# A change to a kernel

A Trainium2 kernel in Tile. Each change is traced through the code before it is run; then its result is given, and at the end why.

## The inputs

From the reference program:

~~~python
D_MODEL = 1024
BATCH = 1
SEQ = 256
DEPTH = 1
DEC_BATCH = 1
DEC_SEQ = 256
PAST_LEN = 128
HEAD_DIM = 64
N_HEADS_A = 8
N_KV_A = 2
WIN_A = 128
DILATED_GROUPS = ((128, 1), (512, 4), (2048, 16))
HB_PER_GROUP = 4
N_HEADS_B = HB_PER_GROUP * len(DILATED_GROUPS)
N_HEADS_M = 4
HEAD_DIM_M = 128
N_MEM = 256
D_FF = 4 * D_MODEL
NUM_BUCKETS = 32
MAX_DIST = 1024
N_BIAS_HEADS = N_HEADS_A + N_HEADS_B
EPS = 1e-6
NEG = -1e30
W_A = N_HEADS_A * HEAD_DIM
W_KV_A = N_KV_A * HEAD_DIM
W_B = N_HEADS_B * HEAD_DIM
W_B_OUT = HB_PER_GROUP * HEAD_DIM
W_M = N_HEADS_M * HEAD_DIM_M
IN_SPLITS = (W_A, W_KV_A, W_KV_A, W_B, W_B, W_B, W_M, D_MODEL, D_MODEL, D_MODEL)
N_IN = sum(IN_SPLITS)
kernel_name = "hybrid_gated_local_dilated_memory_encoder"
_drawn_inputs = setup_inputs
def setup_inputs(seed: int = 0) -> dict:
    key = jax.random.key(seed)
    ks = jax.random.split(key, 20)
    f32 = jnp.float32
    def dense(k, shape):
        return jax.random.normal(k, shape, f32) * (shape[-2] ** -0.5)
    def gain(k, shape):
        return 1.0 + 0.1 * jax.random.normal(k, shape, f32)
    return {
        "x_prompt": jax.random.normal(ks[0], (BATCH, SEQ, D_MODEL), f32),
        "x_sample": jax.random.normal(ks[1], (DEC_BATCH, DEC_SEQ, D_MODEL), f32),
        "mem_prompt": jax.random.normal(ks[2], (BATCH, N_MEM, D_MODEL), f32),
        "mem_sample": jax.random.normal(ks[3], (DEC_BATCH, N_MEM, D_MODEL), f32),
        "rel_bias": 0.5 * jax.random.normal(ks[4], (NUM_BUCKETS, N_BIAS_HEADS), f32),
        "norm1_g": gain(ks[5], (DEPTH, D_MODEL)),
        "w_in": dense(ks[6], (DEPTH, D_MODEL, N_IN)),
        "mem_norm_g": gain(ks[7], (DEPTH, D_MODEL)),
        "w_mem_kv": dense(ks[8], (DEPTH, D_MODEL, 2 * W_M)),
        "sink_logit": 0.5 * jax.random.normal(ks[9], (DEPTH, N_HEADS_A), f32),
        "w_branch_a": dense(ks[10], (DEPTH, W_A, D_MODEL)),
        "w_branch_b": dense(ks[11], (DEPTH, W_B_OUT, D_MODEL)),
        "w_branch_m": dense(ks[12], (DEPTH, W_M, D_MODEL)),
        "w_out": dense(ks[13], (DEPTH, D_MODEL, D_MODEL)),
        "norm2_g": gain(ks[14], (DEPTH, D_MODEL)),
        "w_up": dense(ks[15], (DEPTH, D_MODEL, D_FF)),
        "w_down": dense(ks[16], (DEPTH, D_FF, D_MODEL)),
        "final_norm_g": gain(ks[17], (D_MODEL,)),
    }
def setup_inputs(seed=0):
    import zlib
    import numpy as np
    out = dict(_drawn_inputs(seed))
    spreads = {}
    factors = {'mem_norm_g': 6.249, 'sink_logit': 42.251, 'rel_bias': 3.676}
    for name, (base, spread) in spreads.items():
        noise = np.random.default_rng([zlib.crc32(name.encode()), seed]).standard_normal(out[name].shape)
        drawn = base * np.exp(spread * noise) if base else spread * noise
        out[name] = __import__('jax').numpy.asarray(drawn.astype(out[name].dtype))
    for name, factor in factors.items():
        out[name] = (out[name] * factor).astype(out[name].dtype)
    return out
~~~

## The kernel

This version passes the check below.

~~~python
import math
from contextlib import ExitStack
import numpy as np
import concourse.bass as bass
import concourse.tile as tile
from concourse import mybir
from concourse._compat import with_exitstack
F32 = mybir.dt.float32
F32R = mybir.dt.float32r
AF = mybir.ActivationFunctionType
ALU = mybir.AluOpType
AX = mybir.AxisListType
P = 128
D = 1024
KD = D // P
T = 512
NT = T // P
S = 256
EPS = 1e-6
NEG = -1e30
DIL = 4
NH_A, NH_B = 8, 4
NPH = 2 * DIL - 1
PH = 128
HD, HD_M = 64, 128
def _t5_bucket(rel):
    half = 16
    ret = (rel > 0).astype(np.int32) * half
    n = np.abs(rel)
    max_exact = half // 2
    large = max_exact + (np.log(np.maximum(n, 1) / max_exact) / np.log(1024 / max_exact)
                         * (half - max_exact)).astype(np.int32)
    large = np.minimum(large, half - 1)
    return (ret + np.where(n < max_exact, n, large)).astype(np.int32)
def _constants():
    n = np.arange(PH) - 63
    off = DIL * n[None, :] + np.arange(NPH)[:, None] - (DIL - 1)
    oh = np.zeros((36, NPH, PH), np.float32)
    b = _t5_bucket(off)
    for i in range(32):
        oh[i] = b == i
    oh[32] = np.abs(off) > 128
    oh[33] = np.abs(off) > 64
    oh[34] = 0.0
    oh[35] = off % 16 != 0
    neg = np.zeros((4, 20), np.float32)
    for kind, (h0, n) in enumerate(((0, 8), (8, 4), (12, 4), (16, 4))):
        neg[kind, h0:h0 + n] = NEG
    return oh, neg
class InOrder:
    def __init__(self, tc, engine):
        self.tc, self.engine = tc, engine
    def __getattr__(self, name):
        method = getattr(self.engine, name)
        def call(*args, **kw):
            return self.tc.keep_in_program_order(method(*args, **kw))
        return call
@with_exitstack
def encoder_kernel(ctx: ExitStack, tc: tile.TileContext, a: dict, out: bass.AP):
    nc = tc.nc
    V, A, E = (InOrder(tc, e) for e in (nc.vector, nc.scalar, nc.tensor))
    G, SP = nc.gpsimd, nc.sync
    sb = ctx.enter_context(tc.tile_pool(name="sb", bufs=1))
    ps = ctx.enter_context(tc.tile_pool(name="ps", bufs=8, space=bass.MemoryType.PSUM))
    dr = ctx.enter_context(tc.tile_pool(name="dr", bufs=1, space=bass.MemoryType.DRAM))
    cnt = [0]
    def nm(s):
        cnt[0] += 1
        return f"{s}{cnt[0]}"
    def s4(s="s"):
        return sb.tile([P, 2, T], F32R, tag="s4", name=nm(s), bufs=20)
    def h2(s="h", dt=F32):
        return sb.tile([P, T], dt, tag="h2", name=nm(s), bufs=20)
    def bank(s="ps"):
        return ps.tile([P, 512], F32, tag="ps", name=nm(s))
    def const(s, shape, dt=F32):
        return sb.tile(shape, dt, name=s, tag=s, bufs=1)
    def small(s, n, bufs=6):
        return sb.tile([P, n], F32, tag=s, name=nm(s), bufs=bufs)
    def f(x):
        return x.bitcast(F32)
    def wide(s):
        return sb.tile([P, 512], F32, tag="bias", name=nm(s), bufs=3, padded_shape=[P, 768])
    PHS = ((0, 4), (4, NPH))
    oh = [wide("oh") for _ in PHS]
    ones = const("ones", [P, P])
    V.memset(ones, 1.0)
    gains = const("gains", [P, 3, KD])
    SP.dma_start(gains, a["gains"])
    ident = const("ident", [P, P])
    tab = const("tab", [36, 20])
    sink = const("sink", [P, NH_A])
    mhalf = const("mhalf", [P, NT])
    V.memset(mhalf, -0.5)
    def load_consts():
        SP.dma_start(ident, a["ident"])
        SP.dma_start(tab[0:32], a["rel_bias"])
        SP.dma_start(tab[32:36], a["neg"])
        SP.dma_start(sink, bass.AP(tensor=a["sink"].tensor, offset=a["sink"].offset, ap=[[0, P], [1, NH_A]]))
        for (f0, f1), o in zip(PHS, oh):
            SP.dma_start(o[0:36, :(f1 - f0) * PH], a["onehot"][:, f0 * PH:f1 * PH])
    p = bank("warm")
    for i in range(12):
        E.matmul(p[:, :P], ones, ones, start=True, stop=True)
    units = []
    def unit(fn, *srcs):
        units.append((fn, srcs))
    def raw_tile():
        return sb.tile([P, 1024], F32, tag="raw", name=nm("raw"), bufs=2)
    def w_tile():
        return sb.tile([P, 1024], F32R, tag="w", name=nm("w"), bufs=10)
    sub = [V]
    def halves(raw, hi, lo, c):
        A.activation(hi[:, c], raw[:, c], AF.Copy)
        sub[0].tensor_tensor(lo[:, c], raw[:, c], f(hi[:, c]), op=ALU.subtract)
    def chunk(src, n=1024):
        raw, hi, lo = raw_tile(), w_tile(), w_tile()
        SP.dma_start(raw[:, :n], src)
        halves(raw, hi, lo, slice(0, n))
        return hi, lo
    ahead = [1]
    def run():
        need = [(i, s) for i, (_, srcs) in enumerate(units) for s in srcs]
        got, at = [[] for _ in units], 0
        done = 0
        for i, (fn, srcs) in enumerate(units):
            done += len(srcs)
            for fetch in (True, False):
                while at < min(len(need), done + (0 if fetch else ahead[0])):
                    u, s = need[at]
                    got[u].append(chunk(*s))
                    at += 1
                if fetch:
                    fn(*got[i])
    def mm3(o, wh, wl, xh, xl, first, last):
        E.matmul(o, wh, xh, start=first, stop=False)
        E.matmul(o, wh, xl, start=False, stop=False)
        E.matmul(o, wl, xh, start=False, stop=last)
    def fm(w, X, o):
        n = len(X)
        for k in range(n):
            c = slice(k * P, (k + 1) * P)
            mm3(o, w[0][:, c], w[1][:, c], X[k][:, 0], X[k][:, 1], k == 0, k == n - 1)
    def tm(X, srcs, n, after):
        kk = KD // len(srcs)
        banks = []
        def step(w, i, ts=range(NT)):
            if i == 0:
                banks.extend(bank() for _ in range(NT))
            for t in ts:
                for j in range(kk):
                    k = i * kk + j
                    c = slice(t * P, (t + 1) * P)
                    wc = slice(j * n, (j + 1) * n)
                    mm3(banks[t][:, :n], X[k][:, 0, c], X[k][:, 1, c], w[0][:, wc], w[1][:, wc],
                        k == 0, k == KD - 1)
                if i == len(srcs) - 1:
                    after(t, banks[t][:, :n])
        return [(lambda w, ts=range(NT), i=i: step(w, i, ts), (src, kk * n)) for i, src in enumerate(srcs)]
    def two(src, hi, lo, scale=None):
        A.activation(hi, src, AF.Copy, scale=1.0 if scale is None else scale)
        if scale is None:
            V.tensor_tensor(lo, src, f(hi), op=ALU.subtract)
        else:
            V.scalar_tensor_tensor(lo, src, scale, f(hi), op0=ALU.mult, op1=ALU.subtract)
    def square(accs, r, k, keep=False):
        q = h2("sq") if keep else r
        A.activation(q, r, AF.Square)
        if k < 2:
            accs.append(q)
        else:
            (G, V)[k % 2].tensor_tensor(accs[k % 2], accs[k % 2], q, op=ALU.add)
    def rstd_of(accs, name):
        p = bank()
        for t in range(NT):
            for i in range(2):
                E.matmul(p[:, t:t + 1], accs[i][:, t * P:(t + 1) * P], ones[:, 0:1], start=(i == 0), stop=(i == 1))
        ms = const(name + "ms", [P, NT])
        V.tensor_scalar(ms, p[:, :NT], 1.0 / D, EPS, op0=ALU.mult, op1=ALU.add)
        rp = const(name + "rp", [P, NT])
        G.tensor_tensor(rp, ms, mhalf, op=ALU.pow)
        dg = h2(name + "d")
        V.tensor_tensor(dg.rearrange("p (t c) -> p t c", c=P),
                        ident.unsqueeze(1).to_broadcast([P, NT, P]),
                        rp.unsqueeze(2).to_broadcast([P, NT, P]), op=ALU.mult)
        return rp, dg
    def rows_of(dg):
        p = bank()
        E.matmul(p, ones, dg, start=True, stop=True)
        rf = h2("rf")
        A.activation(rf, p, AF.Copy)
        return rf
    XM, RM, RX, X = [], [], [], []
    MK, MV, mr, pk, xs = [], [], [], [], []
    later = []
    def mem_load(*ks):
        for k in ks:
            r = h2("mr")
            SP.dma_start(r, a["memT"][:, k])
            RM.append(r)
    def mem_split(*ks):
        for k in ks:
            x = s4("m")
            A.activation(x[:, 0], RM[k], AF.Copy, scale=gains[:, 1, k:k + 1])
            V.scalar_tensor_tensor(x[:, 1], RM[k], gains[:, 1, k:k + 1], f(x[:, 0]), op0=ALU.mult,
                                   op1=ALU.subtract)
            XM.append(x)
    def mem_k(w, i, j):
        k = 2 * i + j
        if k == 0:
            pk.extend(bank() for _ in range(4))
        x = XM[k]
        if k == 0:
            for n, (i, xi) in enumerate(((0, 0), (1, 0), (0, 1))):
                for h in range(4):
                    E.matmul(pk[h], w[i][:, h * P:(h + 1) * P], x[:, xi], start=(n == 0), stop=False)
            return
        for h in range(4):
            c = slice(j * 512 + h * P, j * 512 + (h + 1) * P)
            mm3(pk[h], w[0][:, c], w[1][:, c], x[:, 0], x[:, 1], k == 0, k == KD - 1)
    def x_load(*ks):
        for k in ks:
            r = h2("xr")
            SP.dma_start(r, a["xT"][:, k])
            RX.append(r)
    def mem_start():
        msq = []
        ws = [(raw_tile() if i < 2 else sb.tile([P, 1024], F32, tag="s4", name=nm("raw"), bufs=20),
               w_tile(), w_tile()) for i in range(3)]
        two = (slice(0, 512), slice(512, 1024))
        both = slice(0, 1024)
        def w_load(i, cs=(both,)):
            for c in cs:
                (SP if i else A).dma_start(ws[i][0][:, c], a["w_mem"][i][:, c])
        w_load(0, two)
        mem_load(0, 1, 2, 3)
        w_load(1)
        mem_load(4, 5)
        w_load(2)
        mem_load(6, 7)
        load_consts()
        x_load(0, 1, 2, 3)
        for k in range(2):
            halves(*ws[0], two[k])
            mem_split(k)
            mem_k(ws[0][1:], 0, k)
        mem_split(2, 3)
        halves(*ws[1], both)
        ws.append((raw_tile(), w_tile(), w_tile()))
        w_load(3)
        x_load(4, 5, 6, 7)
        mem_k(ws[1][1:], 1, 0)
        mem_k(ws[1][1:], 1, 1)
        mem_split(4, 5)
        halves(*ws[2], both)
        for k in range(4):
            square(msq, RM[k], k)
        mem_k(ws[2][1:], 2, 0)
        mem_k(ws[2][1:], 2, 1)
        mem_split(6, 7)
        for k in range(4, KD):
            square(msq, RM[k], k)
        halves(*ws[3], both)
        mem_k(ws[3][1:], 3, 0)
        rp, dg = rstd_of(msq, "m")
        return ws[3], rp, dg
    def mem_last(w, rp, dg):
        mem_k(w[1:], 3, 1)
        mr.extend((rp, rows_of(dg)))
    st = []
    unit(lambda: st.extend(mem_start()))
    unit(lambda: mem_last(*st))
    def mem_keys():
        for h in range(4):
            m = h2("mk")
            V.tensor_tensor(m, pk[h], mr[1], op=ALU.mult)
            MK.append(m)
    def mem_keys_split():
        for h in range(4):
            x = s4("mk")
            two(MK[h], x[:, 0], x[:, 1])
            MK[h] = x
    unit(mem_keys)
    def mem_v(t, p):
        m = s4("mv")
        two(p, m[:, 0], m[:, 1], mr[0][:, t:t + 1])
        MV.append(m)
    vu = tm(XM, [a["w_mem"][4 + i] for i in range(4)], 512, lambda t, p: later.append(lambda: mem_v(t, p)))
    def x_rows():
        xs.append(rows_of(xs[2][1]))
    def x_split(*ks):
        for k in ks:
            if k < KD:
                r = RX[k]
                V.scalar_tensor_tensor(r, r, gains[:, 0, k:k + 1], xs[3], op0=ALU.mult, op1=ALU.mult)
            if k:
                r, x = RX[k - 1], s4("x")
                A.activation(x[:, 0], r, AF.Copy)
                V.tensor_tensor(x[:, 1], r, f(x[:, 0]), op=ALU.subtract)
                X.append(x)
    def x_squares():
        for k in range(KD):
            square(xs, RX[k], k, True)
    unit(x_squares)
    unit(*vu[0])
    scr = dr.tile([20, NPH, 64, PH], F32, name="scr")
    def tables():
        for (f0, f1), o in zip(PHS, oh):
            w = (f1 - f0) * PH
            p = bank()
            E.matmul(p[0:20, :w], tab, o[0:36, :w], start=True, stop=True)
            ts = wide("tb")
            V.tensor_copy(ts[0:20, :w], p[0:20, :w])
            tbs.append(ts)
    tbs = []
    def spread():
        for (f0, f1), ts in zip(PHS, tbs):
            for ph in range(f0, f1):
                n = 20 if ph == NPH // 2 else 12
                c = slice((ph - f0) * PH, (ph - f0 + 1) * PH)
                G.dma_start(scr[0:n, ph], ts[0:n, c].unsqueeze(1).to_broadcast([n, 64, PH]))
    unit(tables)
    unit(lambda: xs.append(rstd_of(xs, "x")))
    held = []
    unit(lambda w: (held.append(w), vu[1][0](w, (0, 1))), vu[1][1])
    unit(spread)
    unit(x_rows)
    unit(lambda: x_split(0, 1))
    unit(lambda: vu[1][0](held[0], (2, 3)))
    unit(lambda: x_split(2, 3, 4))
    unit(lambda: ahead.__setitem__(0, 2))
    unit(*vu[2])
    unit(lambda: x_split(5, 6, 7, 8))
    unit(*vu[3])
    def bias_rows(dst, h, hstep, nh, ph, nph):
        copy = 64 * PH
        src = bass.AP(tensor=scr.tensor, offset=scr.offset + (h * NPH + ph) * copy + 63,
                      ap=[[PH - 1, 64], [hstep * NPH * copy, nh], [copy, nph], [1, 64]])
        SP.dma_start(dst.rearrange("p h (r j) -> p h r j", j=64), src)
    def sm_tile():
        return sb.tile([P, 2, 384], F32, tag="sp", name=nm("sp"), bufs=3)
    def bias_tile():
        return sb.tile([P, 2, 384], F32, tag="bias", name=nm("bias"), bufs=3)
    biases = []
    def fetch_bias(h, dilated):
        bt = bias_tile()
        for rq in range(4):
            i, rl = divmod(rq, 2)
            ro = slice(rl * 64, (rl + 1) * 64)
            bias_rows(bt[ro, i:i + 1, :S], 8 * dilated + h, 1, 1, 3 - rq, 4)
            if dilated:
                bias_rows(bt[ro, i:i + 1, S:].rearrange("p i (g k) -> p (i g) k", g=2), 12 + h, 4, 2, 3, 1)
        biases.append(bt)
    def exps(s, src, w, st, scale=1.0):
        for i in range(2):
            A.activation(s[:, i, :w], src(i), AF.Exp, bias=st[:, i:i + 1], scale=scale,
                         accum_out=st[:, 2 + i:3 + i])
    def norm(s, w, st):
        V.reciprocal(st[:, 6:8], st[:, 2:4])
        G.tensor_tensor(s[:, :, :w], s[:, :, :w], st[:, 6:8].unsqueeze(2).to_broadcast([P, 2, w]), op=ALU.mult)
    def turn(s, k0, n):
        b = bank("tp")
        for k in range(n):
            for i in range(2):
                E.transpose(b[:, (2 * k + i) * P:(2 * k + i + 1) * P], s[:, i, (k0 + k) * P:(k0 + k + 1) * P],
                            ident)
        return b
    OM, OA, OB = [None] * 4, [None] * 4, [None] * 2
    q_m, q_a, k_a, VA, VB, V12, QB = {}, {}, {}, [], [], {}, {}
    HALF = (slice(0, 64), slice(64, 128))
    def att_m(h, b):
        r = {}
        def s0():
            q = q_m[h]
            p = bank("sc").rearrange("p (i k) -> p i k", i=2)
            for i in range(2):
                c, k = slice(b * S + i * P, b * S + (i + 1) * P), slice(b * S, (b + 1) * S)
                mm3(p[:, i], q[:, 0, c], q[:, 1, c], MK[h][:, 0, k], MK[h][:, 1, k], True, True)
            s, st = sm_tile(), small("st", 8)
            sc = HD_M ** -0.5
            V.tensor_reduce(st[:, 4:6], p, axis=AX.X, op=ALU.max)
            V.tensor_scalar(st[:, 0:2], st[:, 4:6], -sc, None, op0=ALU.mult)
            exps(s, lambda i: p[:, i], S, st, sc)
            r["s"], r["norm"] = s, lambda: norm(s, S, st)
        def s1():
            r["t"] = turn_two(r["s"])
        def s2():
            o = bank("o")
            for k in range(2):
                v, c, t = MV[2 * b + k], slice(h * P, (h + 1) * P), r["t"][:, :, k * S:(k + 1) * S]
                mm3(o[:, :S], v[:, 0, c], v[:, 1, c], t[:, 0], t[:, 1], k == 0, k == 1)
            if b == 0:
                OM[h] = s4("om")
            c = slice(b * S, (b + 1) * S)
            two(o[:, :S], OM[h][:, 0, c], OM[h][:, 1, c])
        return s0, lambda: r["norm"](), s1, s2
    def split_q(p, scale):
        QQ = s4("qq")
        for e in range(2):
            A.activation(QQ[HALF[e], e], p[HALF[e]], AF.Copy, scale=scale)
        for e in range(2):
            u, l = HALF[e], HALF[1 - e]
            V.scalar_tensor_tensor(QQ[l, e], p[u], scale, f(QQ[u, e]), op0=ALU.mult, op1=ALU.subtract)
        return QQ
    def split_k(p):
        KK, KL = s4("kk"), h2("kl", F32R)
        for e in range(2):
            for d in range(2):
                A.activation(KK[HALF[d], e], p[HALF[e]], AF.Copy)
        for e in range(2):
            V.tensor_tensor(KL[HALF[e]], p[HALF[e]], f(KK[HALF[e], e]), op=ALU.subtract)
        return KK, KL
    def scores(o, QQ, KKL, e, b, i):
        KK, KL = KKL
        c = slice(b * S + i * P, b * S + (i + 1) * P)
        k = slice(b * S, (b + 1) * S)
        E.matmul(o, QQ[:, e, c], KK[:, e, k], start=True, stop=False)
        E.matmul(o, QQ[HALF[e], e, c], KL[HALF[e], k], start=False, stop=True)
    def turn_two(s):
        t = sb.tile([P, 2, 512], F32R, tag="pT", name=nm("pT"), bufs=2)
        two(turn(s, 0, 2), t[:, 0], t[:, 1])
        return t
    def values(o, v, t, k, last):
        for n in range(2):
            E.matmul(o, v[k], t[:, n, k * S:(k + 1) * S], start=(k == n == 0), stop=last and n == 1)
    def head_out(o, r, O, e, b):
        if b == 0:
            r["sum"] = h2("sum")
        x = h2("lo")
        A.activation(x[HALF[0], :S], o[HALF[1], :S], AF.Copy)
        V.tensor_tensor(r["sum"][HALF[e], b * S:(b + 1) * S], o[HALF[0], :S], x[HALF[0], :S], op=ALU.add)
        if b:
            h = r["sum"][HALF[e]]
            G.tensor_copy(O[HALF[e], 0], h)
            G.tensor_tensor(O[HALF[e], 1], h, f(O[HALF[e], 0]), op=ALU.subtract)
    def att_a(j, e):
        both = {}
        h = j + 4 * e
        def one(b):
            r = {}
            def s0():
                if b == 0:
                    both["bias"] = biases.pop(0)
                p = bank("sc").rearrange("p (i k) -> p i k", i=2)
                s, st = sm_tile(), small("st", 8)
                for i in range(2):
                    scores(p[:, i], q_a[j], k_a[0], e, b, i)
                for i in range(2):
                    V.tensor_tensor_reduce(s[:, i, :S], p[:, i], both["bias"][:, i, :S], scale=1.0,
                                           scalar=sink[:, h:h + 1], op0=ALU.add, op1=ALU.max,
                                           accum_out=st[:, 4 + i:5 + i])
                V.tensor_scalar(st[:, 0:2], st[:, 4:6], -1.0, None, op0=ALU.mult)
                exps(s, lambda i: s[:, i, :S], S, st)
                A.activation(st[:, 4:6], st[:, 0:2], AF.Exp, bias=sink[:, h:h + 1])
                V.tensor_tensor(st[:, 2:4], st[:, 2:4], st[:, 4:6], op=ALU.add)
                r["s"], r["norm"] = s, lambda: norm(s, S, st)
            def s1():
                r["t"] = turn_two(r["s"])
            def s2():
                o = bank("o")
                for k in range(2):
                    values(o[:, :S], [VA[2 * b + i][:, e] for i in range(2)], r["t"], k, k == 1)
                if OA[j] is None:
                    OA[j] = s4("oa")
                head_out(o, both, OA[j], e, b)
            return s0, lambda: r["norm"](), s1, s2
        return [one(b) for b in range(2)]
    def att_b(j, e):
        both = {}
        h = 2 * j + e
        pr = HALF[e]
        def one(b):
            r = {}
            def s0():
                if b == 0:
                    both["bias"] = biases.pop(0)
                s, st = sm_tile(), small("st", 8)
                for i in range(2):
                    p = bank("sc")
                    scores(p[:, :S], QB[j, 0, 0], QB[j, 0, 1], e, b, i)
                    for rl in range(2):
                        c = slice(b * S + i * P + rl * 64, b * S + i * P + rl * 64 + 64)
                        for g in range(2):
                            E.matmul(p[HALF[rl], S + g * 64:S + (g + 1) * 64],
                                     QB[j, 1 + g, 0][pr, c], QB[j, 1 + g, 1][pr, c], start=True, stop=True)
                    V.tensor_tensor_reduce(s[:, i], p[:, :384], both["bias"][:, i], scale=1.0, scalar=NEG,
                                           op0=ALU.add, op1=ALU.max, accum_out=st[:, 4 + i:5 + i])
                V.tensor_scalar(st[:, 0:2], st[:, 4:6], -1.0, None, op0=ALU.mult)
                exps(s, lambda i: s[:, i], 384, st)
                r["s"], r["norm"] = s, lambda: norm(s, 384, st)
            def s1():
                r["t"] = turn_two(r["s"])
                r["t2"] = h2("pT")
                V.tensor_copy(r["t2"][:, :S], turn(r["s"], 2, 1)[:, :S])
            def s2():
                o = bank("o")
                v = [VB[2 * b + k][:, h] for k in range(2)]
                values(o[:, :S], v, r["t"], 0, False)
                for rk in range(4):
                    c = slice(rk * 64, (rk + 1) * 64)
                    E.matmul(o[HALF[0], c], V12[b, rk][:, h * 64:(h + 1) * 64], r["t2"][:, c], start=False,
                             stop=False)
                values(o[:, :S], v, r["t"], 1, True)
                if OB[j] is None:
                    OB[j] = s4("ob")
                head_out(o, both, OB[j], e, b)
            return s0, lambda: r["norm"](), s1, s2
        return [one(b) for b in range(2)]
    def flush(n=2):
        for fn in later[:n]:
            fn()
        del later[:n]
    def proj(src, use):
        def go(w):
            p = bank()
            fm(w, X, p)
            later.append(lambda: use(p))
        return go, (src,)
    QS = HD ** -0.5
    def put(d, k, scale=1.0):
        def use(p):
            d[k] = h2("q")
            A.activation(d[k], p, AF.Copy, scale=scale)
        return use
    def put_split(d, k, how, *args):
        return lambda p: d.__setitem__(k, how(p, *args))
    def split_m(p):
        x = s4("qm")
        two(p, x[:, 0], x[:, 1])
        return x
    P_m = [proj(a["w_qm"][h], put_split(q_m, h, split_m)) for h in range(4)]
    P_a = [proj(a["w_a"][j], put_split(q_a, j, split_q, QS)) for j in range(4)]
    P_ka = proj(a["w_a"][4], put_split(k_a, 0, split_k))
    P_b = []
    for j in range(2):
        P_b += [proj(a["w_b"][6 * j], put_split(QB, (j, 0, 0), split_q, QS)),
                proj(a["w_b"][6 * j + 1], put_split(QB, (j, 0, 1), split_k))]
        P_b += [proj(a["w_b"][6 * j + 2 * g + n], put(QB, (j, g, n), 1.0 if n else QS))
                for g in (1, 2) for n in range(2)]
    GM = {}
    P_gm = [proj(a["w_g"][ff, 2], put(GM, ff)) for ff in range(KD)]
    def put_v1(t, p):
        if t % 2 == 0:
            va = h2("va", F32R)
            VA.extend(va.rearrange("p (t e n) -> p t e n", t=2, e=2)[:, i] for i in range(2))
        vb = h2("vb", F32R).rearrange("p (h n) -> p h n", h=4)
        VB.append(vb)
        for v, src, n in ((VA[t], p[:, :P], 2), (vb, p[:, P:384], 4)):
            two(src.rearrange("p (h n) -> p h n", h=n), v[:, :, :64], v[:, :, 64:])
    def put_v12(t, p):
        b, i = divmod(t, 2)
        for rl in range(2):
            v = sb.tile([P, S], F32, tag="v12", name=nm("v12"), bufs=8)
            A.activation(v[HALF[0]], p[HALF[rl], :S], AF.Copy)
            V.tensor_copy(v[HALF[1]], p[HALF[rl], S:])
            V12[b, 2 * i + rl] = v
    def delayed(put):
        return lambda t, p: later.append(lambda: put(t, p))
    P_v1 = tm(X, [a["w_v1"][i] for i in range(4)], 384, delayed(put_v1))
    P_v2 = tm(X, [a["w_v2"][i] for i in range(4)], 512, delayed(put_v12))
    att = ([att_m(h, b) for h in range(4) for b in range(2)]
           + [u for j in range(4) for e in range(2) for u in att_a(j, e)]
           + [u for j in range(2) for e in range(2) for u in att_b(j, e)])
    fill = (P_m[1:2] + [P_ka] + P_m[2:3] + P_a[0:1] + P_m[3:4] + P_v1
            + P_a[1:2] + P_v2 + P_a[2:3] + P_b[0:3] + P_a[3:4] + P_b[3:9]
            + P_b[9:12] + P_gm)
    wanted = [(j + 4 * e, 0) for j in range(4) for e in range(2)] + [(h, 1) for h in range(4)]
    unit(lambda: flush(9))
    unit(mem_keys_split)
    unit(lambda: ahead.__setitem__(0, 3))
    unit(lambda: sub.__setitem__(0, G))
    unit(*P_m[0])
    unit(flush)
    unit(*fill.pop(0))
    for n in range(len(att) + 3):
        if n % 2 == 0 and n >= 4 and wanted:
            unit(lambda hd=wanted.pop(0): fetch_bias(*hd))
        for stage, lag in ((3, 3), (1, 1), (2, 2), (0, 0)):
            if 0 <= n - lag < len(att):
                unit(att[n - lag][stage])
        unit(flush)
        if fill:
            unit(*fill.pop(0))
    unit(lambda: flush(9))
    unit(lambda: sub.__setitem__(0, V))
    while fill:
        unit(*fill.pop(0))
        unit(flush)
    MG, wb, sg = [], [], {}
    def gate(w, ff, br):
        p = bank()
        fm(w, X, p)
        g = h2("g")
        A.activation(g, p, AF.Sigmoid)
        sg[ff, br] = g
    def branches(w, *more):
        ff = len(MG)
        if more:
            wb[:] = more
        A.activation(GM[ff], GM[ff], AF.Sigmoid)
        sg[ff, 2] = GM[ff]
        c0 = (ff % 4) * 256
        parts = ((w[0][:, :512], w[1][:, :512], OA), (wb[0][0][:, c0:c0 + 256], wb[0][1][:, c0:c0 + 256], OB),
                 (w[0][:, 512:], w[1][:, 512:], OM))
        for br, (wh, wl, O) in enumerate(parts):
            p = bank()
            fm((wh, wl), O, p)
            V.tensor_tensor(sg[ff, br], p, sg[ff, br], op=ALU.mult)
        eng = V if ff == KD - 1 else G
        eng.tensor_tensor(sg[ff, 0], sg[ff, 0], sg[ff, 1], op=ALU.add)
        eng.tensor_tensor(sg[ff, 0], sg[ff, 0], sg[ff, 2], op=ALU.add)
        MG.append(sg[ff, 0])
    M = []
    def merge(*ks):
        for k in ks:
            x = s4("mg")
            A.activation(x[:, 0], MG[k], AF.Copy)
            (V, G)[k % 2 if k < KD - 1 else 0].tensor_tensor(x[:, 1], MG[k], f(x[:, 0]), op=ALU.subtract)
            M.append(x)
    for ff in range(KD):
        for br in range(2):
            unit(lambda w, ff=ff, br=br: gate(w, ff, br), (a["w_g"][ff, br],))
        if ff == KD - 1:
            unit(lambda: merge(*range(KD - 1)))
        unit(branches, (a["w_bam"][ff],), *([(a["w_bb"][ff // 4],)] if ff % 4 == 0 else []))
    unit(lambda: merge(KD - 1))
    X1, H = [], []
    def out_proj(w):
        ff = len(H)
        r = h2("xr")
        A.dma_start(r, a["xT"][:, ff])
        p = bank()
        fm(w, M, p)
        V.tensor_tensor(r, p, r, op=ALU.add)
        X1.append(r)
        x = s4("h")
        A.activation(x[:, 0], r, AF.Copy, scale=gains[:, 2, ff:ff + 1])
        V.scalar_tensor_tensor(x[:, 1], r, gains[:, 2, ff:ff + 1], f(x[:, 0]), op0=ALU.mult,
                               op1=ALU.subtract)
        H.append(x)
    for ff in range(KD):
        unit(out_proj, (a["w_o"][ff],))
    acc = {}
    ss = const("ss", [P, NT, 2])
    rr = const("rr", [P, NT])
    def turn_x1(t, hh):
        b = bank("tp")
        for i in range(4):
            E.transpose(b[:, i * P:(i + 1) * P], X1[4 * hh + i][:, t * P:(t + 1) * P], ident)
        acc[t, hh] = h2("acc")
        A.activation(acc[t, hh], b, AF.Copy)
        A.activation(wide("junk"), b, AF.Square, accum_out=ss[:, t, hh:hh + 1])
    def inv_ms():
        V.tensor_tensor(rr, ss[:, :, 0], ss[:, :, 1], op=ALU.add)
        V.tensor_scalar(rr, rr, 1.0 / D, EPS, op0=ALU.mult, op1=ALU.add)
        V.reciprocal(rr, rr)
    U = {}
    def up(w, qq, ff):
        p = bank()
        fm(w, H, p)
        r = h2("r")
        A.activation(r, p, AF.Relu)
        V.tensor_tensor(r, r, r, op=ALU.mult)
        u = s4("u")
        A.activation(u[:, 0], r, AF.Copy)
        V.tensor_tensor(u[:, 1], r, f(u[:, 0]), op=ALU.subtract)
        U.setdefault(qq, []).append(u)
    gf = []
    fs = const("fs", [P, NT, 3])
    fr = const("fr", [P, NT])
    def load_gf():
        for hh in range(2):
            g = wide("gf")
            A.dma_start(g, bass.AP(tensor=a["gf"].tensor, offset=a["gf"].offset + hh * T, ap=[[0, P], [1, T]]))
            gf.append(g)
    def add_down(t, hh, p, last=False):
        y = acc[t, hh]
        V.scalar_tensor_tensor(y, p, rr[:, t:t + 1], y, op0=ALU.mult, op1=ALU.add)
        if last:
            A.activation(wide("junk"), y, AF.Square, accum_out=fs[:, t, 0:1])
            V.tensor_tensor(y, y, gf[hh], op=ALU.mult)
    def final(t, c, n):
        r = fr[:, t:t + 1]
        V.tensor_reduce(r, fs[:, t, :n], axis=AX.X, op=ALU.add)
        V.tensor_scalar(r, r, 1.0 / D, EPS, op0=ALU.mult, op1=ALU.add)
        G.tensor_tensor(r, r, mhalf[:, 0:1], op=ALU.pow)
        V.tensor_tensor(acc[t, 1][:, c], acc[t, 1][:, c], gf[1][:, c], op=ALU.mult)
        A.activation(acc[t, 0], acc[t, 0], AF.Copy, scale=r)
        V.tensor_scalar(acc[t, 1], acc[t, 1], r, None, op0=ALU.mult)
        for hh in range(2):
            (A, SP)[hh].dma_start(out[t * P:(t + 1) * P, hh * 512:(hh + 1) * 512], acc[t, hh])
    def last_down(*ws):
        flush(NT)
        Uq = U[3]
        for t in range(NT):
            c = slice(t * P, (t + 1) * P)
            cols = ((0, 512),) if t < NT - 1 else ((0, 256), (256, 512))
            for part, (n0, n1) in enumerate(cols):
                p = bank()[:, :n1 - n0]
                for k in range(KD):
                    wh, wl = ws[k // 2]
                    w = slice((k % 2) * 512 + n0, (k % 2) * 512 + n1)
                    mm3(p, Uq[k][:, 0, c], Uq[k][:, 1, c], wh[:, w], wl[:, w], k == 0, k == KD - 1)
                y = acc[t, 1][:, n0:n1]
                V.scalar_tensor_tensor(y, p, rr[:, t:t + 1], y, op0=ALU.mult, op1=ALU.add)
                A.activation(wide("junk")[:, n0:n1], y, AF.Square, accum_out=fs[:, t, 1 + part:2 + part])
                if n1 < 512:
                    V.tensor_tensor(y, y, gf[1][:, n0:n1], op=ALU.mult)
            final(t, slice(n0, n1), 1 + len(cols))
    for qq in range(4):
        for ff in range(KD):
            unit(lambda w, qq=qq, ff=ff: up(w, qq, ff), (a["w_up"][8 * qq + ff],))
            if qq == 0:
                unit(lambda ff=ff: turn_x1(ff // 2, ff % 2))
        if qq == 0:
            unit(inv_ms)
            unit(load_gf)
        uq = U.setdefault(qq, [])
        if qq == 3:
            unit(lambda: ahead.__setitem__(0, 4))
        for hh in range(2):
            srcs = [a["w_dn"][qq, hh, i] for i in range(4)]
            if qq == 3 and hh:
                unit(last_down, *[(s,) for s in srcs])
            else:
                def after(t, p, hh=hh, qq=qq):
                    if qq < 3:
                        add_down(t, hh, p)
                    else:
                        later.append(lambda: add_down(t, hh, p, True))
                for u in tm(uq, srcs, 512, after):
                    unit(*u)
    run()
def _tokens(x):
    return x.reshape(S // DIL, DIL, D).transpose(1, 0, 2).reshape(S, D)
def _cols(w, n):
    return w.reshape(KD, P, n, P).transpose(2, 1, 0, 3).reshape(n, P, KD * P)
def _rows(w):
    return w.reshape(4, 2, P, -1).transpose(0, 2, 1, 3).reshape(4, P, -1)
def _layout(i):
    w = i["w_in"][0]
    at = np.cumsum([0, 512, 128, 128, 768, 768, 768, 512, 1024, 1024, 1024])
    qa, ka, va, qb, kb, vb, qm, ga, gb, gm = (w[:, at[n]:at[n + 1]] for n in range(10))
    o = {}
    x = np.concatenate([_tokens(i["x_prompt"]), _tokens(i["x_sample"])])
    o["xT"] = x.T.reshape(KD, P, T).transpose(1, 0, 2)
    m = np.concatenate([i["mem_prompt"][0], i["mem_sample"][0]])
    o["memT"] = m.T.reshape(KD, P, T).transpose(1, 0, 2)
    o["gains"] = np.stack([i["norm1_g"][0], i["mem_norm_g"][0], i["norm2_g"][0]]).reshape(3, KD, P).transpose(2, 0, 1)
    o["gf"] = i["final_norm_g"].reshape(1, D)
    o["sink"] = i["sink_logit"].reshape(1, NH_A)
    o["rel_bias"] = i["rel_bias"]
    o["ident"] = np.eye(P, dtype=np.float32)
    oh, neg = _constants()
    o["onehot"] = oh.reshape(36, NPH * PH)
    o["neg"] = neg
    wm = i["w_mem_kv"][0]
    o["w_mem"] = np.concatenate([_rows(wm[:, :512]), _rows(wm[:, 512:])])
    o["w_qm"] = _cols(qm, 4)
    qap = qa.reshape(D, 2, 4, 64).transpose(0, 2, 1, 3).reshape(D, 512)
    o["w_a"] = _cols(np.concatenate([qap, ka], 1), 5)
    o["w_v1"] = _rows(np.concatenate([va, vb[:, :256]], 1))
    o["w_v2"] = _rows(vb[:, 256:])
    tiles = []
    for j in range(2):
        for g in range(3):
            c = slice(g * 256 + j * P, g * 256 + (j + 1) * P)
            tiles += [qb[:, c], kb[:, c]]
    o["w_b"] = _cols(np.concatenate(tiles, 1), 12)
    o["w_g"] = np.stack([_cols(g, 8) for g in (ga, gb, gm)], 1)
    wa = i["w_branch_a"][0].reshape(2, 4, 64, D).transpose(1, 0, 2, 3).reshape(4, P, 8, P)
    wm = i["w_branch_m"][0].reshape(4, P, 8, P)
    o["w_bam"] = np.concatenate([wa, wm]).transpose(2, 1, 0, 3).reshape(8, P, 8 * P)
    o["w_bb"] = i["w_branch_b"][0].reshape(2, P, 2, 4, P).transpose(2, 1, 3, 0, 4).reshape(2, P, 8 * P)
    o["w_o"] = _cols(i["w_out"][0], 8)
    o["w_up"] = _cols(i["w_up"][0], 32)
    o["w_dn"] = i["w_down"][0].reshape(4, 4, 2, P, 2, 512).transpose(0, 4, 1, 3, 2, 5).reshape(4, 2, 4, P, 1024)
    return {k: np.ascontiguousarray(v) for k, v in o.items()}
def kernel(**inputs):
    import concourse.bacc as bacc
    from concourse.bass_utils import run_bass_kernel_spmd
    nc = bacc.Bacc("TRN2", target_bir_lowering=False, num_devices=1)
    arrays, args = {}, {}
    for name, v in _layout({k: np.asarray(v) for k, v in inputs.items()}).items():
        arrays["in_" + name] = v
        args[name] = nc.dram_tensor("in_" + name, v.shape, mybir.dt.from_np(v.dtype), kind="ExternalInput").ap()
    out = nc.dram_tensor("out", (T, D), F32, kind="ExternalOutput").ap()
    with tile.TileContext(nc) as tc:
        encoder_kernel(tc, args, out)
    r = run_bass_kernel_spmd(nc, [arrays], core_ids=[0])
    y = np.asarray(r.results[0]["out"]).reshape(2, DIL, S // DIL, D).transpose(0, 2, 1, 3).reshape(2, 1, S, D)
    return np.ascontiguousarray(y[0]), np.ascontiguousarray(y[1])
~~~

## The check

Each version is built for the chip and then run in the instruction-level simulator with its race detector on. The run must end, and the outputs must be finite and agree with the reference within bounds. A version can fail by a data race, a semaphore race, a deadlock, NaN or inf, wrong values, a read of memory that it has not written, or a refusal by the build. The simulator fills memory that was never written with NaN and refuses most reads of bytes that still belong to an earlier tile. Tile gives a tile its slot at its first write; tiles of one tag take their slots in the order in which the code first writes them, while other ready work may be reordered; a deadlock over slots is found when the kernel is built.

## Change 1, to the kernel above

~~~diff
--- before.py
+++ after.py
@@ -68,7 +68,7 @@
         cnt[0] += 1
         return f"{s}{cnt[0]}"
     def s4(s="s"):
-        return sb.tile([P, 2, T], F32R, tag="s4", name=nm(s), bufs=20)
+        return sb.tile([P, 2, T], F32R, tag="s4", name=nm(s), bufs=21)
     def h2(s="h", dt=F32):
         return sb.tile([P, T], dt, tag="h2", name=nm(s), bufs=20)
     def bank(s="ps"):
@@ -225,7 +225,7 @@
             RX.append(r)
     def mem_start():
         msq = []
-        ws = [(raw_tile() if i < 2 else sb.tile([P, 1024], F32, tag="s4", name=nm("raw"), bufs=20),
+        ws = [(raw_tile() if i < 2 else sb.tile([P, 1024], F32, tag="s4", name=nm("raw"), bufs=21),
                w_tile(), w_tile()) for i in range(3)]
         two = (slice(0, 512), slice(512, 1024))
         both = slice(0, 1024)
@@ -303,7 +303,7 @@
             square(xs, RX[k], k, True)
     unit(x_squares)
     unit(*vu[0])
-    scr = dr.tile([20, NPH, 64, PH], F32, name="scr")
+    scr = dr.tile([20, NPH, PH], F32, name="scr")
     def tables():
         for (f0, f1), o in zip(PHS, oh):
             w = (f1 - f0) * PH
@@ -318,7 +318,7 @@
             for ph in range(f0, f1):
                 n = 20 if ph == NPH // 2 else 12
                 c = slice((ph - f0) * PH, (ph - f0 + 1) * PH)
-                G.dma_start(scr[0:n, ph], ts[0:n, c].unsqueeze(1).to_broadcast([n, 64, PH]))
+                G.dma_start(scr[0:n, ph], ts[0:n, c])
     unit(tables)
     unit(lambda: xs.append(rstd_of(xs, "x")))
     held = []
@@ -333,9 +333,8 @@
     unit(lambda: x_split(5, 6, 7, 8))
     unit(*vu[3])
     def bias_rows(dst, h, hstep, nh, ph, nph):
-        copy = 64 * PH
-        src = bass.AP(tensor=scr.tensor, offset=scr.offset + (h * NPH + ph) * copy + 63,
-                      ap=[[PH - 1, 64], [hstep * NPH * copy, nh], [copy, nph], [1, 64]])
+        src = bass.AP(tensor=scr.tensor, offset=scr.offset + (h * NPH + ph) * PH,
+                      ap=[[1, 64], [hstep * NPH * PH, nh], [PH, nph], [1, 64]])
         SP.dma_start(dst.rearrange("p h (r j) -> p h r j", j=64), src)
     def sm_tile():
         return sb.tile([P, 2, 384], F32, tag="sp", name=nm("sp"), bufs=3)
@@ -394,28 +393,34 @@
             c = slice(b * S, (b + 1) * S)
             two(o[:, :S], OM[h][:, 0, c], OM[h][:, 1, c])
         return s0, lambda: r["norm"](), s1, s2
+    def by64(x):
+        return x.rearrange("p (r j) -> p r j", j=64)
+    def turned(x):
+        x = by64(x)
+        return bass.AP(tensor=x.tensor, offset=x.offset + 63, ap=[*x.ap[:-1], [-1, 64]])
     def split_q(p, scale):
         QQ = s4("qq")
         for e in range(2):
-            A.activation(QQ[HALF[e], e], p[HALF[e]], AF.Copy, scale=scale)
+            A.activation(by64(QQ[HALF[e], e]), turned(p[HALF[e]]), AF.Copy, scale=scale)
         for e in range(2):
             u, l = HALF[e], HALF[1 - e]
-            V.scalar_tensor_tensor(QQ[l, e], p[u], scale, f(QQ[u, e]), op0=ALU.mult, op1=ALU.subtract)
+            V.scalar_tensor_tensor(by64(QQ[l, e]), turned(p[u]), scale, by64(f(QQ[u, e])), op0=ALU.mult,
+                                   op1=ALU.subtract)
         return QQ
     def split_k(p):
-        KK, KL = s4("kk"), h2("kl", F32R)
+        KK, KL = s4("kk"), s4("kl")
         for e in range(2):
             for d in range(2):
                 A.activation(KK[HALF[d], e], p[HALF[e]], AF.Copy)
         for e in range(2):
-            V.tensor_tensor(KL[HALF[e]], p[HALF[e]], f(KK[HALF[e], e]), op=ALU.subtract)
+            for d in range(2):
+                V.tensor_tensor(KL[HALF[d], e], p[HALF[e]], f(KK[HALF[d], e]), op=ALU.subtract)
         return KK, KL
     def scores(o, QQ, KKL, e, b, i):
-        KK, KL = KKL
         c = slice(b * S + i * P, b * S + (i + 1) * P)
         k = slice(b * S, (b + 1) * S)
-        E.matmul(o, QQ[:, e, c], KK[:, e, k], start=True, stop=False)
-        E.matmul(o, QQ[HALF[e], e, c], KL[HALF[e], k], start=False, stop=True)
+        for n, K in enumerate(KKL):
+            E.matmul(o, QQ[:, e, c], K[:, e, k], start=(n == 0), stop=(n == 1))
     def turn_two(s):
         t = sb.tile([P, 2, 512], F32R, tag="pT", name=nm("pT"), bufs=2)
         two(turn(s, 0, 2), t[:, 0], t[:, 1])
@@ -428,7 +433,8 @@
             r["sum"] = h2("sum")
         x = h2("lo")
         A.activation(x[HALF[0], :S], o[HALF[1], :S], AF.Copy)
-        V.tensor_tensor(r["sum"][HALF[e], b * S:(b + 1) * S], o[HALF[0], :S], x[HALF[0], :S], op=ALU.add)
+        V.tensor_tensor(turned(r["sum"][HALF[e], b * S:(b + 1) * S]), by64(o[HALF[0], :S]), by64(x[HALF[0], :S]),
+                        op=ALU.add)
         if b:
             h = r["sum"][HALF[e]]
             G.tensor_copy(O[HALF[e], 0], h)
@@ -517,10 +523,10 @@
             later.append(lambda: use(p))
         return go, (src,)
     QS = HD ** -0.5
-    def put(d, k, scale=1.0):
+    def put(d, k, scale=1.0, query=False):
         def use(p):
             d[k] = h2("q")
-            A.activation(d[k], p, AF.Copy, scale=scale)
+            A.activation(by64(d[k]), turned(p) if query else by64(p), AF.Copy, scale=scale)
         return use
     def put_split(d, k, how, *args):
         return lambda p: d.__setitem__(k, how(p, *args))
@@ -535,7 +541,7 @@
     for j in range(2):
         P_b += [proj(a["w_b"][6 * j], put_split(QB, (j, 0, 0), split_q, QS)),
                 proj(a["w_b"][6 * j + 1], put_split(QB, (j, 0, 1), split_k))]
-        P_b += [proj(a["w_b"][6 * j + 2 * g + n], put(QB, (j, g, n), 1.0 if n else QS))
+        P_b += [proj(a["w_b"][6 * j + 2 * g + n], put(QB, (j, g, n), 1.0 if n else QS, not n))
                 for g in (1, 2) for n in range(2)]
     GM = {}
     P_gm = [proj(a["w_g"][ff, 2], put(GM, ff)) for ff in range(KD)]
~~~

### Trace

1. The hunks, in order.
 - Tag "s4" goes from 20 to 21 slots in `s4` and in the raw tile of `mem_start`.
 - `scr` shrinks to [20, 7, 128].
 - `spread` writes [n, 128] without the broadcast.
 - `bias_rows` reads with a row step of 1.
 - `by64` and `turned` are new.
 - `split_q` reads `p` reversed inside each group of 64 columns.
 - `split_k` makes `KL` an s4 tile with both halves filled; it was an h2 tile.
 - `scores` runs two full-height matmuls.
 - `head_out` writes `sum` through `turned`.
 - `put` gains `query`, and `P_b` passes `not n`.

2. Does SBUF still fit? Bytes per partition:
 - s4 21×4096 = 86016; h2 20×2048 = 40960; raw 8192; w 40960.
 - bias 3×3072 = 9216; sp 9216; pT 2×4096 = 8192; v12 8×1024 = 8192. Subtotal 210944.
 - Small tiles, rounded up to 32: ones 512, ident 512, gains 96, tab 96, sink 32, mhalf 32, four ms/rp 128, st 6×32 = 192, ss 32, rr 32, fs 64, fr 32. Subtotal 1760.

 The total is 212704 against about 212,800, so only about 100 bytes remain. The Trainium skill gives about 208 KiB usable; the sum fits, narrowly.

3. Is the bias still right? The old address was 63 + 127a + j in copies of 128 elements, which is entry 63 − a + j. The new address is entry a + j, so partition a now holds query 63 − a. The largest index is 63 + 63 = 126, below 128. Strides `hstep * NPH * PH` and `PH` match the new `scr` shape. Rows 12 and above are written only at phase 3, and `12 + h` is read only at phase 3. Every byte read is written.

4. Are all queries reversed to match? `turned` turns [64, 512] into [64, 8, 64], adds 63 to the offset and steps −1, staying inside each group. `split_q` stores the hi part reversed. The lo part subtracts the already reversed `QQ[u, e]` in plain order from a reversed `p`, which agrees. Dilated queries use `put(..., not n)`: n = 0 is reversed, n = 1 (keys) is not. `by64(d[k])` is paired with `by64(p)` for keys.

 The score rows, `t` and `t2` columns and `o` columns are therefore all reversed within 64. The `c` slices in `att_b` are whole groups. `head_out` writes `turned(sum[...])` from plain `o` and `x`, which undoes the reversal. `att_m` uses `split_m`, untouched. The order closes at that write.

5. `scores`: `QQ[:, e]` has hi in half e and lo in the other half. `KK[:, e]` holds key hi twice, and `KL[:, e]` now holds key lo twice. The sum is (qhi + qlo)·khi + (qhi + qlo)·klo. All 128 partitions of both `KL` planes are written by the e, d loops, so no NaN is read.

 Legality of `V.tensor_tensor(KL[HALF[d], e], p[HALF[e]], f(KK[HALF[d], e]))`: for d ≠ e the inputs start at different partitions, but one is PSUM and one SBUF. The skill's vector page restricts two SBUF inputs, and its PSUM page allows one PSUM input. Both hold.

6. Do 21 s4 slots suffice when three `KL` tiles move in? The live count runs along `att` (m 0–7, a 8–23, b 24–31), with s2 at lag 3.
 - After `mem_keys_split`: X 8, MV 4, MK 4 = 16.
 - n=1: qm0 and MK0 end; `split_k` adds two, giving 18.
 - n=3: OM0 gives 20; s0 then ends qm1 and MK1.
 - n=5: OM1 gives 21, then qm2 and MK2 end.
 - n=10: MV ends, giving 15; qa1 makes 16.
 - `OA[j]` is first written only in `if b:`, so at n = 12, 16, 20, 24.
 - n=16: X 8, OM 4, k_a 2, OA 2, qa2, QB0 3 = 20. n=18: qa3 gives 21. n=19 frees qa2. n=20: OA2 gives 21.
 - n=22: the flush of `w_b[6]` wants a `QQ`, a 22nd tile, while k_a and qa3 are last read by att 23's scores at n=23.

7. Is n=22 a cycle? The `QQ` activation stalls ScalarE, and the vector lines behind it wait too. TensorE still has the `w_b[7]` projection, `values` of att 20, the transposes of att 21 and the scores of att 23 to run. The weights of `w_b[7]` were split earlier, since `ahead` is 3. The `t` of att 20 was made at n=22 in s1, before the flush. The reciprocal for att 21 ran at n=22 before the flush.

 The banks needed are the held `w_b[6]`, `w_b[7]`, o, tp and sc: five of eight. TensorE reaches the last read without ScalarE, three slots return, and `QQ` proceeds. There is no cycle.

8. Later crowding. n=23: X 8, OM 4, OA 3, QB0 3, QB1 3 = 21. n=24: OA3 is a 22nd, first written by `G.tensor_copy`. `G` is not wrapped in `InOrder`, so the norms of later heads may pass it. QB0 ends with att 27's scores at n=27, which need no OA3.

 Until then the stalled copies hold a few `sum` tiles in h2: VB 4, VA 2, QB 8, two sums, lo and t2 tiles stay under 20, and h2 lost the `kl` tiles. OB0 at n=28 comes after the release. No scalar or vector s4 write lies between n=24 and n=27. This one also drains.

 The tail is lighter: OM 4, OA 4, OB 2 and seven merge tiles make 17.

9. Negative steps: the vector pages list a step of −1 as ordinary for access patterns, and dim 0 is untouched. `turned` keeps `x.tensor`, as the old `scr` pattern did. How the dependency tracker bounds a negative step is not printed. The bytes lie within the same slice of the same tile.

10. Weighing: values, legality and space close, space by about 100 bytes. The riskiest new access is the s4 allocation at n=22 and n=24, closed by TensorE's independent path to att 23 and by `G` being free to reorder around `G.tensor_copy(O[HALF[e], 0], h)`. The remaining doubt is a slot deadlock or a builder refusal. The forecast is a pass.

Verdict before the run: it passes the check (chance of passing: 76 in 100).

### Result

The version passed the check. It also gave the right result on a Trainium2 chip.

## Why change 1 passed

A near version deadlocked:

~~~text
DeadlockException: Deadlock detected!
Tile kl417_2279 (needed by I-2284, InstTensorTensor from kernel.py::56) is waiting for a slot of tag 's4' of pool 'sb' (bufs=20); all of that tag's slots are held by kk322_1774, kk416_2278, kl323_1775, oa245_1374, oa300_1665, oa355_1961, om146_808, om173_951, om193_1081, om217_1224, qq309_1699, qq402_2208, x81_438, x82_454, x83_458, x84_462, x91_502, x92_506, x93_510, x94_513.
Tile bias450_2475 (needed by I-2476, InstDMACopy from kernel.py::338) is waiting for a slot of tag 'bias' of pool 'sb' (bufs=3); all of that tag's slots are held by bias368_2023, bias394_2165, bias422_2319.
[cut]
~~~

From that version to this one:

~~~diff
--- before.py
+++ after.py
@@ -69,5 +69,5 @@
         return f"{s}{cnt[0]}"
     def s4(s="s"):
-        return sb.tile([P, 2, T], F32R, tag="s4", name=nm(s), bufs=20)
+        return sb.tile([P, 2, T], F32R, tag="s4", name=nm(s), bufs=21)
     def h2(s="h", dt=F32):
         return sb.tile([P, T], dt, tag="h2", name=nm(s), bufs=20)
@@ -226,5 +226,5 @@
     def mem_start():
         msq = []
-        ws = [(raw_tile() if i < 2 else sb.tile([P, 1024], F32, tag="s4", name=nm("raw"), bufs=20),
+        ws = [(raw_tile() if i < 2 else sb.tile([P, 1024], F32, tag="s4", name=nm("raw"), bufs=21),
                w_tile(), w_tile()) for i in range(3)]
         two = (slice(0, 512), slice(512, 1024))
~~~

The weakest point is tag `s4` at the flush of n=23. The change turns `KL` from an `h2` tile into an `s4` tile, so k_a, QB0 and QB1 each take one more slot. After att 23's scores free qa3 and k_a's two tiles, the live set is X 8, OM 4, OA 3, QB0 3 and QB1 3 (qq, kk, kl), which is 21. `bufs=21` holds them all.

With `bufs=20` the near version names exactly the first 20 (x 8, om 4, oa 3, qq309, kk322, kl323, qq402, kk416). The waiter is kl417, needed by I-2284, an `InstTensorTensor`: the lo subtraction of `split_k`, issued on `V`. `V` is wrapped in `InOrder`, so the bias adds of att 24 and later wait behind it. TensorE, also in program order, needs the first of these for att 24's transposes, which stand before att 27's scores. Those scores are the last reads of QB0, so no slot returns. The stalled bias450 likely follows from the same block, since `V` reads the biases.

One tile is still over at n=24: OA3 is a 22nd. Its first writer is `G.tensor_copy`, and `G` is not held in program order, so later norms can go first until QB0 ends. The deciding rule, that a first write waits for a slot, comes from the stated check and the message.

The trace in hindsight. The forecast was right. Step 8 decided it: its 21 tiles at n=23 equal the 21 slots, and the near version's list is that set less one `kl`. Recounted: 212704 bytes against about 212,800 leaves about 100; n=16 gives 20, n=18 gives 21, n=20 gives 21, and n=22 wants 22 until three slots return. The trace named n=22 and n=24 as riskiest; n=23, with no slot to spare, is where one fewer breaks. The result settles the space sum and the doubt in step 9 about negative steps: the build took them, and the version gave the right result in the simulator and on the chip. The effect of other slot counts is not run.

To carry over. When a tile moves to another tag, recount that tag's live tiles at each first write. Where the count exceeds `bufs`, check whether the waiting writer's engine is kept in program order ahead of work that leads to the freeing read.
